# A change to a kernel

A Trainium2 kernel in raw Bass. Each change is traced through the code before it is run; then its result is given, and at the end why.

## The inputs

From the reference program:

~~~python
D_MODEL = 1024
BATCH = 1
SEQ = 1024
DEPTH = 2
DEC_BATCH = 8
DEC_SEQ = 4
PAST_LEN = 2048
PAGE_SIZE = 128
N_EVEN = (DEPTH + 1) // 2
N_ODD = DEPTH // 2
EPS = 1e-6
A_HEAD_DIM = 64
A_HEADS_PER_GROUP = 4
A_GROUPS = ((128, 1), (512, 4), (2048, 16))
A_N_GROUPS = len(A_GROUPS)
A_HEADS = A_N_GROUPS * A_HEADS_PER_GROUP
A_OUT = A_HEADS_PER_GROUP * A_HEAD_DIM
A_QKV = 3 * A_HEADS * A_HEAD_DIM
A_BLOCK = 128
A_SCALE = A_HEAD_DIM ** -0.5
N_BUCKETS = 32
BUCKET_MAX_DIST = 2048
B_HEAD_DIM = 64
B_HEADS = 12
B_WIDTH = B_HEADS * B_HEAD_DIM
DECAY_LORA = 64
AAA_LORA = 64
GATE_LORA = 160
B_COLS = 3 * B_WIDTH + DECAY_LORA + AAA_LORA + GATE_LORA
E_COLS = A_QKV + B_COLS
MIX_WIDTH = A_OUT + B_WIDTH
LNX_EPS = 64e-5
C_EXPAND = 128
C_HEADS = D_MODEL // C_EXPAND
C_FDIM = C_HEADS * C_EXPAND
C_VDIM_HEAD = D_MODEL // C_HEADS
C_COLS = 2 * C_FDIM + 2 * D_MODEL
C_CHUNK = 64
D_FF = 4 * D_MODEL
kernel_name = 'hybrid_dilated_rwkv7_hgrn2_step'
~~~

The reference program's inputs, by name, type and shape:

~~~text
x_prompt: float32 [1, 1024, 1024]
x_sample: float32 [8, 4, 1024]
cache_a0: float32 [1, 8, 128, 2, 4, 64]
cache_a1: float32 [1, 8, 512, 2, 4, 64]
cache_a2: float32 [1, 8, 2048, 2, 4, 64]
state_b_shift: float32 [1, 8, 2592]
state_b_wkv: float32 [1, 8, 12, 64, 64]
state_c: float32 [1, 8, 8, 128, 128]
rel_bias: float32 [32, 12]
norm_mix: float32 [2, 1024]
norm_mlp: float32 [2, 1024]
norm_final: float32 [1024]
e_w_in: float32 [1, 1024, 4896]
e_mu: float32 [1, 2592]
e_w0: float32 [1, 768]
e_w2: float32 [1, 64, 768]
e_a0: float32 [1, 768]
e_a2: float32 [1, 64, 768]
e_g2: float32 [1, 160, 768]
e_k_k: float32 [1, 768]
e_k_a: float32 [1, 768]
e_r_k: float32 [1, 12, 64]
e_lnx_w: float32 [1, 768]
e_lnx_b: float32 [1, 768]
e_w_out: float32 [1, 1024, 1024]
c_w_in: float32 [1, 1024, 4096]
c_lb_raw: float32 [2, 1024]
c_norm: float32 [1, 1024]
c_w_out: float32 [1, 1024, 1024]
mlp_up: float32 [2, 1024, 4096]
mlp_down: float32 [2, 4096, 1024]
~~~

## The kernel

This version passes the check below. Parts that the changes do not touch are left out, as marked.

~~~python
from contextlib import ExitStack, contextmanager
import numpy as np
import concourse.bass as bass
from concourse import mybir
F32 = mybir.dt.float32
F32R = mybir.dt.float32r
BF16 = mybir.dt.bfloat16
U8 = mybir.dt.uint8
ALU = mybir.AluOpType
ACT = mybir.ActivationFunctionType
AX = mybir.AxisListType
P = 128
D = 1024
KC = D // P
SEQ = 1024
NSEQ, DSEQ = 8, 4
NS = NSEQ * DSEQ
T = SEQ + NS
NT = 3
TC = T // NT
# ... lines 21 to 24 left out
        self.sem, self.known, self.count = sem, known, 0
# ... lines 26 to 29 left out
    def step(self, label=None):
        self.count += 1
        if label is not None:
            assert label not in self.inside or self.base is None, label
            if self.base is None:
                self.known[label] = (0, self.count, 0, 1)
            else:
                self.inside.append(label)
                self.known[label] = (self.base, self.count - self.base, self.known.get(label, (0, 0, 1, 1))[2],
                                     self.rounds)
        return 1
    @contextmanager
    def loop(self, engine, rounds, first=0):
# ... lines 43 to 55 left out
        self.steps = {name: Steps(ctx.enter_context(nc.semaphore(f"{name}_done")), known)
                      for name in ("pe", "act", "dve", "pool")}
        self.pe_done, self.act_done, self.dve_done, self.pool_done = (s.sem for s in self.steps.values())
    def value(self, label, i=None, lag=0):
        if label not in self.known:
            return 1
        base, place, per, rounds = self.known[label]
        if per == 0:
            return base + place
        if i is None:
            return base + (rounds - 1 - lag) * per + place
        if isinstance(i, int):
            return base + (i - lag) * per + place
        assert base + place - lag * per > 0 or base == 0, label
        return i * per + (base + place - lag * per)
    def sem(self, label):
        return self.steps[label.split(".")[0]].sem
    def at(self, label, i=None, lag=0):
        return self.sem(label), self.value(label, i, lag)
    def before(self, label, i=None):
# ... lines 76 to 82 left out
W_SLOTS = 3
# ... lines 84 to 88 left out
ARENA = CONST + 9216
# ... lines 90 to 93 left out
HALF, HALF_LOWER, MASKS = 21, 27, 28
VEC = {}
# ... lines 96 to 105 left out
class Kernel:
    def __init__(self, nc, ctx, io, known):
        self.nc, self.ctx, self.io = nc, ctx, io
        self.plan = Plan(nc, ctx, known)
# ... lines 110 to 121 left out
        self.ident = self.at("ident", [P, P], F32, o); o += 512
        self.ones = self.at("ones", [P, P], F32, o); o += 512
        self.half_ones = self.at("half_ones", [P, P], F32, o); o += 512
        self.masks = self.at("masks", [P, MASKS, P], U8, o); o += MASKS * P
        self.masks_in = self.at("masks_in", [P, MASKS, P], F32, ARENA + 57472)
        self.seq_mask = self.at("seq_mask", [2 * NS, NSEQ], F32, o); o += NSEQ * 4
        self.ident2 = self.at("ident2", [P, 64], F32, o); o += 256
        self.last_rows = self.at("last_rows", [P, 9 * 21], F32, o); o += 9 * 21 * 4
        self.one_less_ka = self.at("one_less_ka", [P, 6], F32, o); o += 24
        self.shift = self.at("shift", [P, 8 * 21], F32, o); o += 8 * 21 * 4
        assert o <= ARENA, o - ARENA
        self.x = self.at("x", [P, KC, T], F32, X_AT)
        self.psum = ctx.enter_context(nc.psum_tensor("psum", [P, 8, 512], F32))
# ... lines 135 to 137 left out
    def at(self, name, shape, dtype, offset):
        size = {F32: 4, F32R: 4, BF16: 2, U8: 1}[dtype]
        for n in shape[1:]:
            size *= n
        assert offset % 4 == 0 and offset + size <= 229368, (name, offset + size - 229368)
        return self.nc.alloc_sbuf_tensor_at(name, shape, dtype, offset=offset, align_bytes=4)
    def sem(self, name):
        if name not in self.dma_sems:
            self.dma_sems[name] = self.ctx.enter_context(self.nc.semaphore(name))
        return self.dma_sems[name]
    def column(self, name, c, lo=0, hi=P):
        n = VEC[name][0] + c
        return self.vec[lo:hi, n:n + 1]
    def level(self, n, w=None):
        mask = self.masks[:, HALF + n].rearrange("p (w t) -> p w t", w=2)
# ... lines 153 to 155 left out
    def near(self):
        return self.masks[:, HALF_LOWER, 0:64].unsqueeze(1).broadcast_to([P, 4, 64])
    def known_alias(self, name, label):
        self.plan.known[name] = self.plan.known[label]
        for s in self.plan.steps.values():
            if s.base is not None and label in s.inside:
                s.inside.append(name)
# ... lines 163 to 174 stand in the diff
        hi, lo = (w.rearrange("p k c -> p (k c)") for w in (slots or self.slots)[slot])
        pool.wait_ge(self.sem("w_loaded"), (n + 1) * 16)
        s = plan.steps["pool"]
        pool.tensor_tensor(hi, raw, self.zeros, ALU.add).then_inc(s.sem, s.step())
        pool.wait_ge(s.sem, n * 2 + self.pool_first + 1)
        pool.tensor_tensor(lo, raw, hi.bitcast(F32), ALU.subtract).then_inc(s.sem, s.step())
    def weight_ready(self, pe, n):
        pe.wait_ge(self.plan.steps["pool"].sem, (n + 1) * 2 + self.pool_first)
    def product(self, pe, slot, bank, c, acts=None, ks=range(KC), start=True, stop=True):
        out = self.psum[:, bank, 0:TC]
        cols = slice(c * TC, (c + 1) * TC)
        w_hi, w_lo = self.slots[slot]
        hi, lo = acts or self.acts[0]
        for k in ks:
            for m, (w, h) in enumerate(((w_hi, hi), (w_hi, lo), (w_lo, hi))):
                last = pe.matmul(out, w[:, k, :], h[:, k, cols], start=(start and k == ks[0] and m == 0),
                                 stop=(stop and k == ks[-1] and m == 2))
        return last
class Norm:
    STEPS, LATE = KC * NT, 12
    def __init__(self, K, name, gain, ready, free, act, scratch):
        self.K, self.n, self.gain, self.ready, self.free = K, name, gain, ready, free
        self.hi, self.lo = K.acts[act]
        self.sq = K.at(f"{name}_sq", [P, 4, TC], F32, scratch)
        self.acc = K.at(f"{name}_acc", [P, NT, TC], F32, scratch + 16 * TC)
        self.rstd = K.at(f"{name}_rstd", [P, NT, TC], F32, scratch + 28 * TC)
        self.h = K.at(f"{name}_h", [P, 4, TC], F32, scratch + 40 * TC)
    def cols(self, t):
        c = t // KC
        return slice(c * TC, (c + 1) * TC)
    def act_square(self, act, t):
        K, n, at = self.K, self.n, self.K.plan.at
        s = K.plan.steps["act"]
        c, k = divmod(t, KC)
        act.wait_ge(*self.ready(c, k))
        if t == 0:
            for label in self.free:
                act.wait_ge(*at(label))
        if k == 0:
            dst = self.acc[:, c]
        else:
            dst = self.sq[:, t % 4]
            if t >= 5:
                act.wait_ge(*at(f"dve.{n}.acc{t - 4 if (t - 4) % KC else t - 5}"))
        act.activation(dst, K.x[:, k, self.cols(t)], ACT.Square).then_inc(s.sem, s.step(f"act.{n}.sq{t}"))
    def act_root(self, act, c):
        K, n, at = self.K, self.n, self.K.plan.at
# ... lines 222 to 227 left out
    def act_high(self, act, t):
        K, n, at = self.K, self.n, self.K.plan.at
        s = K.plan.steps["act"]
        act.wait_ge(*at(f"dve.{n}.h{t}"))
        act.activation(self.hi[:, t % KC, self.cols(t)], self.h[:, t % 4], ACT.Copy).then_inc(s.sem, s.step(f"act.{n}.hi{t}"))
# ... lines 233 to 242 left out
    def dve_sum(self, dve, t):
        K, n, at = self.K, self.n, self.K.plan.at
# ... lines 245 to 248 left out
        dve.wait_ge(*at(f"act.{n}.sq{t}"))
        if k > 1:
            dve.wait_ge(*at(f"dve.{n}.acc{t - 1}"))
        dve.tensor_tensor(self.acc[:, c], self.acc[:, c], self.sq[:, t % 4], ALU.add).then_inc(s.sem, s.step(f"dve.{n}.acc{t}"))
    def dve_scale(self, dve, t):
        K, n, at = self.K, self.n, self.K.plan.at
# ... lines 255 to 257 left out
        if t >= 4:
            dve.wait_ge(*at(f"dve.{n}.lo{t - 4}"))
        dve.scalar_tensor_tensor(out=self.h[:, t % 4], in0=K.x[:, k, self.cols(t)], scalar=K.column(self.gain, k),
                                 in1=self.rstd[:, c], op0=ALU.mult, op1=ALU.mult).then_inc(s.sem, s.step(f"dve.{n}.h{t}"))
    def dve_low(self, dve, t):
        K, n, at = self.K, self.n, self.K.plan.at
        s = K.plan.steps["dve"]
        k, cols = t % KC, self.cols(t)
        dve.wait_ge(*at(f"act.{n}.hi{t}"))
        dve.tensor_tensor(self.lo[:, k, cols], self.h[:, t % 4], self.hi[:, k, cols].bitcast(F32), ALU.subtract)\
            .then_inc(s.sem, s.step(f"dve.{n}.lo{t}"))
# ... lines 269 to 277 left out
    def pe_sum(self, pe, c):
        K, n, at = self.K, self.n, self.K.plan.at
        s = K.plan.steps["pe"]
        pe.wait_ge(*at(f"dve.{n}.acc{KC * c + KC - 1}"))
        if c == 2:
            pe.wait_ge(*at(f"act.{n}.ln0"))
        pe.matmul(K.psum[:, 6 + c % 2, 0:TC], K.ones[:, :], self.acc[:, c], start=True, stop=True)\
            .then_inc(s.sem, s.step(f"pe.{n}.sum{c}"))
    def end(self):
        return f"dve.{self.n}.lo{self.STEPS - 1}"
# ... lines 288 to 313 stand in the diff
            if t >= a + 2:
                self.dve_low(dve, t - 2)
        self.dve_low(dve, b - 2)
        self.dve_low(dve, b - 1)
class FinalNorm(Norm):
    def __init__(self, K, name, gain, ready, free, act, scratch):
        super().__init__(K, name, gain, ready, free, act, scratch)
# ... lines 321 to 323 left out
    def dve_late(self, dve, t):
        K, n, at = self.K, self.n, self.K.plan.at
# ... lines 326 to 328 left out
        c, k = divmod(t, KC)
# ... lines 330 to 334 left out
    def store(self, sp):
        K, n = self.K, self.n
        for t in range(0, self.STEPS, 2):
            sp.wait_ge(*K.plan.at(f"dve.{n}.y{t + 1}"))
            sp.dma_start(K.io["y"][:, t % KC:t % KC + 2, self.cols(t)], self.y[:, t % 8:t % 8 + 2])\
                .then_inc(K.sem(f"y_stored{t // 2 % 4}"), 16)
        for b in range(4):
            sp.wait_ge(K.sem(f"y_stored{b}"), 3 * 16)
class Ahead:
    def __init__(self, K, name, gain, out, act):
        self.K, self.n, self.gain, self.out = K, name, gain, out
        self.hi, self.lo = K.acts[act]
        self.rstd = K.at(f"{name}_rstd", [P, NT, TC], F32, LEFT + 2 * W_TILE)
        self.sq = K.at(f"{name}_sq", [P, 2, TC], F32, LEFT + 2 * W_TILE + WIDE)
        self.acc = K.at(f"{name}_acc", [P, NT, TC], F32, LEFT + 2 * W_TILE + WIDE + 8 * TC)
    def act(self, act):
        K, n, at = self.K, self.n, self.K.plan.at
        s = K.plan.steps["act"]
        def square(k, c):
            m = NT * k + c
            if k == 0:
                dst = self.acc[:, c]
            else:
                dst = self.sq[:, m % 2]
                if m >= NT + 2:
                    act.wait_ge(*at(f"dve.{n}.acc{m - 2}"))
            act.activation(dst, K.x[:, k, c * TC:(c + 1) * TC], ACT.Square).then_inc(s.sem, s.step(f"act.{n}.sq{m}"))
# ... lines 362 to 383 left out
    def low(self, dve, k, c=None):
        K, n, at = self.K, self.n, self.K.plan.at
        s = K.plan.steps["dve"]
        cols = slice(0, T) if c is None else slice(c * TC, (c + 1) * TC)
        name = f"{k}" if c is None else f"{k}.{c}"
        dve.wait_ge(*at(f"act.{n}.hi{name}"))
        dve.scalar_tensor_tensor(out=self.lo[:, k, cols], in0=K.x[:, k, cols], scalar=K.column(self.gain, k),
                                 in1=self.hi[:, k, cols].bitcast(F32), op0=ALU.mult, op1=ALU.subtract)\
            .then_inc(s.sem, s.step(f"dve.{n}.lo{name}"))
    def add(self, dve, k):
        K, n, at = self.K, self.n, self.K.plan.at
        s = K.plan.steps["dve"]
        for c in range(NT):
            m = NT * k + c
            dve.wait_ge(*at(f"act.{n}.sq{m}"))
            if k > 1:
                dve.wait_ge(*at(f"dve.{n}.acc{m - NT}"))
# ... lines 401 to 416 left out
    def pe_sum(self, pe):
        K, n, at = self.K, self.n, self.K.plan.at
        s = K.plan.steps["pe"]
        pe.wait_ge(*at(f"dve.{n}.acc{NT * KC - 1}"))
        for c in range(NT):
            if c == 2:
                pe.wait_ge(*at(f"act.{n}.ln0"))
            pe.matmul(K.psum[:, 6 + c % 2, 0:TC], K.ones[:, :], self.acc[:, c], start=True, stop=True)\
                .then_inc(s.sem, s.step(f"pe.{n}.sum{c}"))
    def wait_chunk(self, pe, c):
        at = self.K.plan.at
        pe.wait_ge(*at(f"dve.{self.n}.lo{KC - 2}"))
        pe.wait_ge(*at(f"dve.{self.n}.lo{KC - 1}.{c}"))
class MLP:
    GROUPS, RING, CHUNKS = FF_TILES // 2, 6, 30
    def __init__(self, K, name, w0, norm, after, act):
        self.K, self.n, self.w0, self.norm, self.after = K, name, w0, norm, after
        self.hi, self.lo = K.acts[act]
# ... lines 435 to 492 left out
        K, n, plan = self.K, self.n, self.K.plan
# ... lines 494 to 539 left out
    def act(self, act):
        K, n, plan = self.K, self.n, self.K.plan
        s = plan.steps["act"]
        def do(section, p, what, g, i, chunk):
# ... lines 544 to 561 left out
            for m in range(2 * NT):
# ... lines 563 to 565 left out
                if m >= 2:
                    act.wait_ge(plan.dve_done, plan.value(f"dve.{here}.lo{(m - 2) // NT}.{(m - 2) % NT}", i))
# ... lines 568 to 572 left out
    def dve(self, dve):
        K, n, plan = self.K, self.n, self.K.plan
        s = plan.steps["dve"]
        def do(section, p, what, g, i, chunk):
            here = f"{n}.{section}{p}"
            if what == "up":
                def low(m):
# ... lines 580 to 583 left out
                    dve.tensor_tensor(self.u_lo[:, 2 * g + j, cols], self.u[:, m % 2],
                                      self.u_hi[:, 2 * g + j, cols].bitcast(F32), ALU.subtract)\
                        .then_inc(s.sem, s.step(f"dve.{here}.lo{j}.{c}"))
                for m in range(2 * NT):
# ... lines 588 to 590 left out
                    if section == "head" and j == 0:
                        dve.wait_ge(*plan.at(f"act.{self.norm.n}.rms{c}"))
# ... lines 593 to 619 left out
    def ready(self, c, k):
        return self.K.plan.at(f"dve.{self.n}.tail2.add{k}.{c}")
# ... lines 622 to 640 left out
        K = self.K
# ... lines 642 to 650 left out
class Setup:
    def act(self, act, K):
        io, plan = K.io, K.plan
# ... lines 654 to 663 stand in the diff
        act.wait_ge(plan.dve_done, plan.value("dve.setup.shift"))
        act.activation(K.derived[:, 32:48], K.derived[:, 32:48], ACT.Exp).then_inc(s.sem, s.step("act.setup.exp"))
    def dve(self, dve, K):
        plan = K.plan
        s = plan.steps["dve"]
        d = K.derived
        dve.memset(K.ones[:, :], 1.0).then_inc(s.sem, s.step())
        dve.memset(d[:, 0:1], EPS).then_inc(s.sem, s.step())
        dve.memset(d[:, 1:2], 0.0).then_inc(s.sem, s.step("dve.setup.zero"))
        dve.wait_ge(K.sem("vec_loaded"), 16)
    def dve_masks(self, dve, K):
        plan = K.plan
        s = plan.steps["dve"]
        d = K.derived
        dve.wait_ge(K.sem("constants_loaded"), 6 * 16)
        dve.tensor_copy(K.masks[:], K.masks_in[:]).then_inc(s.sem, s.step("dve.setup.masks"))
        lo, hi = (K.vec[:, VEC[n][0]:VEC[n][0] + KC] for n in ("lb0", "lb1"))
        dve.tensor_tensor(d[:, 48:56], lo, hi, ALU.max).then_inc(s.sem, s.step("dve.setup.max"))
        dve.wait_ge(plan.dve_done, plan.value("dve.setup.max"))
        dve.tensor_tensor(d[:, 32:40], lo, d[:, 48:56], ALU.subtract).then_inc(s.sem, s.step())
        dve.tensor_tensor(d[:, 40:48], hi, d[:, 48:56], ALU.subtract).then_inc(s.sem, s.step("dve.setup.shift"))
        dve.wait_ge(plan.act_done, plan.value("act.setup.exp"))
        dve.tensor_tensor(d[:, 48:56], d[:, 32:40], d[:, 40:48], ALU.add).then_inc(s.sem, s.step("dve.setup.sum"))
        dve.wait_ge(plan.dve_done, plan.value("dve.setup.sum"))
        dve.reciprocal(d[:, 56:64], d[:, 48:56]).then_inc(s.sem, s.step("dve.setup.rec"))
        dve.wait_ge(plan.dve_done, plan.value("dve.setup.rec"))
        dve.tensor_tensor(d[:, 8:16], d[:, 40:48], d[:, 56:64], ALU.mult).then_inc(s.sem, s.step("dve.setup.lb"))
        dve.wait_ge(plan.dve_done, plan.value("dve.setup.lb"))
        dve.tensor_scalar(d[:, 16:24], d[:, 8:16], -1.0, 1.0, ALU.mult, ALU.add)\
            .then_inc(s.sem, s.step("dve.setup.end"))
HEADS_A, HD, WINDOW = 4, 64, 128
DILATION = (1, 4, 16)
# ... lines 696 to 698 left out
REL = 3 * P - 1
def unit(ap, u):
    return ap[:, u * P:(u + 1) * P]
class MixA:
    def __init__(self, K, w0, norm, low_rank):
        self.K, self.w0, self.norm, self.low_rank = K, w0, norm, low_rank
# ... lines 705 to 716 left out
        self.rel = put("rel", 76160, [4, 3, REL])
# ... lines 718 to 722 left out
    def bank(self, g, j):
        return j % 6 if g == 0 else j % 3
# ... lines 725 to 734 left out
    def bias_pe(self, pe):
        K, plan = self.K, self.K.plan
# ... lines 737 to 740 left out
        last.then_inc(plan.steps["pe"].sem, plan.steps["pe"].step("pe.A.rel"))
    def bias_dve(self, dve):
        K, plan = self.K, self.K.plan
        dve.wait_ge(plan.pe_done, plan.value("pe.A.rel"))
        dve.wait_ge(K.sem("rel_loaded"), 48)
        for g in range(3):
            dve.tensor_tensor(self.rel[:, g], self.rel[:, g], K.psum[0:4, 3 + g, 0:REL], ALU.add)\
                .then_inc(plan.steps["dve"].sem, plan.steps["dve"].step(f"dve.A.rel{g}"))
    def bias_act(self, act):
        K, plan = self.K, self.K.plan
        loaded = K.sem("rel_loaded")
# ... lines 752 to 759 stand in the diff
                      bass.AP(rel.tensor, rel.offset, [[0, P], [4 * REL, 3], [1, 4 * REL]])).then_inc(K.sem("rel_stored"), 16)
    def bias_load(self, act, g):
        K = self.K
        rows = K.io["bias_rows"]
        src = bass.AP(rows.tensor, rows.offset + g * P * 4 * REL + P - 1,
                      [[4 * REL - 1, P], [REL, HEADS_A], [1, 2 * P]])
        act.dma_start(self.bias[:], src).then_inc(K.sem("bias_loaded"), 16)
    def project(self, pe, g, j):
        K, plan = self.K, self.K.plan
# ... lines 769 to 778 stand in the diff
        elif g:
# ... lines 780 to 786 stand in the diff
        n, c = self.order(g)[j]
        if g == 2 and j == 0:
            act.wait_ge(K.sem("kv_stored0"), 64)
        act.wait_ge(plan.pe_done, plan.value(f"pe.A{g}.in{n}.{c}"))
        qkv = self.qkv[g % 2]
        r, prompt, bank = DILATION[g], min(SEQ - c * TC, TC), self.bank(g, j)
        dst = qkv[:, n, 0:SEQ].rearrange("p (c i) -> p i c", c=r)[:, c * TC // r:(c * TC + prompt) // r]
        ins = act.activation(dst, ps[:, bank, 0:prompt].rearrange("p (i c) -> p i c", c=r), ACT.Copy)
        if prompt < TC:
            ins = act.activation(qkv[:, n, SEQ:T], ps[:, bank, prompt:TC], ACT.Copy)
# ... lines 797 to 799 left out
            act.dma_start(K.io["kv"][g, n - 2], qkv[:, n]).then_inc(K.sem(f"kv_stored{g}"), 16)
    def pe(self, pe, samples):
        K, plan, ps = self.K, self.K.plan, self.K.psum
# ... lines 803 to 810 stand in the diff
                nonlocal count
                for _ in range(next(places)):
                    if g < 2:
# ... lines 814 to 817 left out
            for u in range(0, NB, 2):
# ... lines 819 to 824 left out
                for k in range(2):
                    for n in range(2):
                        last = pe.transpose(ps[:, b, (2 * k + n) * P:(2 * k + n + 1) * P],
                                            unit(qkv[:, 4 + n], u + k), K.ident[:, :])
# ... lines 829 to 891 left out
        for b in range(NB):
            pe.wait_ge(plan.dve_done, plan.value(f"dve.A.out{b // 4}"))
            bank = 3 + b % 4
# ... lines 895 to 901 left out
    def act(self, act, samples):
        K, plan, ps = self.K, self.K.plan, self.K.psum
# ... lines 904 to 909 left out
        for g in range(3):
# ... lines 911 to 924 left out
            for kind in range(3):
                act.wait_ge(plan.pe_done, plan.value(f"pe.A{g}.row{kind}"))
                dst, size = (self.kv_rows[:, kind - 1, g], NS) if kind else (self.q_rows[:, g], 2 * NS)
# ... lines 928 to 998 left out
    def dve(self, dve, samples):
        K, plan, ps = self.K, self.K.plan, self.K.psum
        s = plan.steps["dve"]
        for g in range(3):
            og = self.og[g]
            dve.wait_ge(K.sem("bias_loaded"), 16 * (g + 1))
            if g == 2:
                dve.memset(self.bias[64:P, :, P:P + 64], FAR).then_inc(s.sem, s.step("dve.A2.cut"))
                dve.wait_ge(plan.dve_done, plan.value("dve.A2.cut"))
            for u in range(NB):
                x = slice(P * self.halves(g, u)[0], 2 * P)
                dve.wait_ge(plan.pe_done, plan.value(f"pe.A{g}.s{u}"))
                if u >= 2:
                    dve.wait_ge(plan.pe_done, plan.value(f"pe.A{g}.pT{u - 2}"))
                elif g:
                    dve.wait_ge(plan.pe_done, plan.value(f"pe.A{g - 1}.pT{NB - 2 + u}"))
                for n in range(2):
                    dve.scalar_tensor_tensor(
                 out=self.s[:, u % 2, n::2, x],
                 in0=ps[:, 3 + n, :].rearrange("p (h x) -> p h x", h=2)[:, :, x], scalar=SCALE,
                 in1=self.bias[:, n::2, x], op0=ALU.mult, op1=ALU.add).then_inc(s.sem, s.step(f"dve.A{g}.s{u}.{n}"))
                dve.wait_ge(plan.dve_done, plan.value(f"dve.A{g}.s{u}.1"))
                dve.tensor_reduce(og[:, u, 260:264], self.s[:, u % 2, :, x], AX.X, ALU.max, negate=True)\
                    .then_inc(s.sem, s.step(f"dve.A{g}.max{u}"))
                if (g, u) == (2, 1):
                    samples.dve_query(dve)
                if g == 2 and u >= 3:
                    self.dve_near(dve, u - 3)
        samples.dve_scores(dve, 0)
        samples.dve_scores(dve, 1)
        self.dve_merge(dve)
# ... lines 1030 to 1042 left out
        K, plan, s = self.K, self.K.plan, self.K.plan.steps["dve"]
# ... lines 1044 to 1074 left out
        K, plan, s = self.K, self.K.plan, self.K.plan.steps["dve"]
# ... lines 1076 to 1097 left out
        K = self.K
# ... lines 1099 to 1102 left out
class SampleA:
# ... lines 1104 to 1106 left out
        self.K, self.rwkv = K, rwkv
# ... lines 1108 to 1138 left out
        io = self.K.io
        cut = slice(256 * part, 256 * part + 256)
# ... lines 1141 to 1149 left out
        for at, count, src in self.source(q, part):
            engine.dma_start(self.cache[slot][:, at:at + count], src).then_inc(self.K.sem(f"cache_loaded{slot}"), 16)
    def act_query(self, act):
        K = self.K
# ... lines 1154 to 1158 left out
        K, plan = self.K, self.K.plan
# ... lines 1160 to 1164 left out
    def act_new(self, act):
        K = self.K
        rows, rel = K.io["rows"], K.io["bias_rows"]
# ... lines 1168 to 1171 left out
        for kind, dst in ((1, self.kn), (2, self.vn)):
# ... lines 1173 to 1186 left out
        for kind, dst in ((0, self.kn), (1, self.vn)):
# ... lines 1188 to 1191 left out
        K, plan, ps = self.K, self.K.plan, self.K.psum
# ... lines 1193 to 1229 left out
        K, plan = self.K, self.K.plan
# ... lines 1231 to 1233 left out
        K, plan, ps = self.K, self.K.plan, self.K.psum
# ... lines 1235 to 1255 left out
    def dve(self, dve):
        K, plan, ps = self.K, self.K.plan, self.K.psum
# ... lines 1258 to 1290 left out
        for q in reversed(range(NSEQ)):
            dst = self.p[:, :, :, 2 * q * (q + 3):2 * q * (q + 3) + HEADS_A]
            src = ps[:, 4, 0:3 * P].rearrange("p (g t h) -> p g t h", g=3, h=HEADS_A)[:, :, DSEQ * q:DSEQ * q + DSEQ]
# ... lines 1294 to 1306 left out
        K, plan, ps = self.K, self.K.plan, self.K.psum
# ... lines 1308 to 1315 left out
        K, plan, ps = self.K, self.K.plan, self.K.psum
# ... lines 1317 to 1333 left out
        K, plan, ps = self.K, self.K.plan, self.K.psum
# ... lines 1335 to 1362 left out
        plan, ps = self.K.plan, self.K.psum
        s = plan.steps["pe"]
        for n, after in ((1, "on"), (0, "o")):
# ... lines 1366 to 1370 left out
class MixB:
# ... lines 1372 to 1376 left out
        self.K, self.w0 = K, w0
# ... lines 1378 to 1409 left out
        self.last = take("last", [P, NSEQ])
# ... lines 1411 to 1423 left out
        self.A = K.at("b_A", [P, 2, 4, P], F32, e_at + 3 * WIDE)
# ... lines 1425 to 1464 left out
        K, s = self.K, self.K.plan.steps["pe"]
# ... lines 1466 to 1469 left out
    def evacuate(self, act, i, n, c):
        K, ps, at = self.K, self.K.psum, self.K.plan.at
# ... lines 1472 to 1485 left out
        src = ps[:, self.unit_bank(i, n, c), 0:TC]
# ... lines 1487 to 1509 left out
        K, plan, ps = self.K, self.K.plan, self.K.psum
        s = plan.steps["pe"]
        B = self.banks
        at = plan.at
# ... lines 1514 to 1638 left out
        K, plan, ps, B = self.K, self.K.plan, self.K.psum, self.banks
        s, at, raw = plan.steps["pe"], self.K.plan.at, self.raw[i % 2]
        for x, src, after in (("a", self.e[0], "aT"), ("b", raw[0], "bT"), ("k", self.e[1], "kT"), ("v", self.rkv[2], "x2s")):
# ... lines 1642 to 1647 left out
        plan, ps, B = self.K.plan, self.K.psum, self.banks
        s, raw = plan.steps["pe"], self.raw[i % 2]
        aT, bT = self.e[0], raw[0]
        last = {}
# ... lines 1652 to 1673 left out
        plan, ps, B = self.K.plan, self.K.psum, self.banks
# ... lines 1675 to 1678 left out
        last = {}
# ... lines 1680 to 1687 left out
        plan, ps, B = self.K.plan, self.K.psum, self.banks
        s, at, raw = plan.steps["pe"], self.K.plan.at, self.raw[i % 2]
# ... lines 1690 to 1693 left out
        last = {}
# ... lines 1695 to 1702 left out
        plan, ps, B = self.K.plan, self.K.psum, self.banks
        s, at = plan.steps["pe"], self.K.plan.at
# ... lines 1705 to 1713 left out
        plan, ps, B = self.K.plan, self.K.psum, self.banks
        s, at = plan.steps["pe"], self.K.plan.at
# ... lines 1716 to 1725 left out
        plan, ps, B = self.K.plan, self.K.psum, self.banks
# ... lines 1727 to 1775 left out
    def pe_MN(self, pe, i, G):
# ... lines 1777 to 1779 left out
        bank = B.of(f"{i}.MN{G}")
# ... lines 1781 to 1878 left out
    def pe_sample_GW(self, pe, i):
# ... lines 1880 to 1884 left out
        bank = B.of(f"{i}.sGW")
# ... lines 1886 to 1931 left out
    def act(self, act, out):
# ... lines 1933 to 1936 left out
        def load_x(k):
            act.dma_start(K.x[:, k], K.io["x_in"][:, k]).then_inc(K.sem("x_loaded"), 16)
# ... lines 1939 to 2321 left out
    def dve_near(self, dve, i, G):
# ... lines 2323 to 2335 left out
        for e in range(2):
            bank = ps[:, B.of(f"{i}.LN{G}e{e}"), :]
# ... lines 2338 to 2340 left out
    def dve_score(self, dve, i, G, name, mask):
        K, plan, ps, B = self.K, self.K.plan, self.K.psum, self.banks
        s, at = plan.steps["dve"], self.K.plan.at
        dst = {"KA": self.KA, "RB": self.RB, "RK": self.RK}[name]
# ... lines 2345 to 2363 left out
    def dve_MN(self, dve, i, G):
        K, plan, ps, B = self.K, self.K.plan, self.K.psum, self.banks
        s, at = plan.steps["dve"], self.K.plan.at
        bank = ps[:, B.of(f"{i}.MN{G}"), :].rearrange("p (w j x) -> p w j x", w=2, j=4)
# ... lines 2368 to 2387 left out
    def dve_sample_scores(self, dve, i):
# ... lines 2389 to 2395 left out
        for e in range(2):
            bank = ps[0:NS, B.of(f"{i}.ssce{e}"), 0:5 * NS].rearrange("p (n t) -> p n t", n=5)
# ... lines 2398 to 2425 left out
class LowRank:
# ... lines 2427 to 2436 left out
    def evacuate(self, act, j):
# ... lines 2438 to 2444 left out
        src = ps[:, j % 2, 0:TC]
# ... lines 2446 to 2454 left out
    def act(self, act):
        K, plan, m = self.K, self.K.plan, self.m
        s = plan.steps["act"]
        act.wait_ge(plan.dve_done, plan.value("dve.low.x2"))
        act.activation(m.low[0:64], m.low[0:64], ACT.Tanh).then_inc(s.sem, s.step("act.low.tanh"))
        act.activation(m.g_hi[:], m.g_hi[:], ACT.Sigmoid).then_inc(s.sem, s.step("act.low.sig1"))
        act.activation(m.g_lo[:], m.g_lo[:], ACT.Sigmoid).then_inc(s.sem, s.step("act.low.end"))
    def dve(self, dve):
        K, plan, m = self.K, self.K.plan, self.m
        s = plan.steps["dve"]
        for n in range(3):
            dve.memset(m.raw[1][n][:, 0:1], 0.0).then_inc(s.sem, s.step())
            pads = m.raw[1][n][:, 1 + SEQ:].rearrange("p (q w) -> p q w", w=DSEQ + 1)[:, :, 0]
            dve.tensor_copy(pads, K.shift[:, 8 * (18 + n):8 * (19 + n)]).then_inc(s.sem, s.step())
        dve.memset(m.reset[:], 1.0).then_inc(s.sem, s.step("dve.low.ones"))
        dve.wait_ge(plan.dve_done, plan.value("dve.low.ones"))
        dve.memset(m.reset[:, 0:SEQ].rearrange("p (b t) -> p b t", t=P)[:, :, 0], 0.0).then_inc(s.sem, s.step())
        dve.memset(m.reset[:, SEQ:T].rearrange("p (q w) -> p q w", w=DSEQ)[:, :, 0], 0.0).then_inc(s.sem, s.step())
        o, ka = VEC["k_a"][0], VEC["k_a"][1]
        dve.tensor_scalar(K.one_less_ka[:, :], K.vec[:, o:o + ka], -1.0, 1.0, ALU.mult, ALU.add)\
            .then_inc(s.sem, s.step("dve.low.zero"))
        dve.wait_ge(plan.dve_done, plan.value("dve.low.zero"))
        for n in range(3):
            raw, x = m.raw[1][n], (m.low, m.g_hi, m.g_lo)[n]
            dve.wait_ge(plan.act_done, plan.value(f"act.low.in{n}.{NT - 1}"))
            mid = raw[:, 1 + SEQ:].rearrange("p (q w) -> p q w", w=DSEQ + 1)
            xs = x[:, SEQ:T].rearrange("p (q w) -> p q w", w=DSEQ)
            at = 9 * (18 + n)
            dve.tensor_copy(K.last_rows[:, at:at + 1], raw[:, SEQ:SEQ + 1]).then_inc(s.sem, s.step())
            dve.tensor_copy(K.last_rows[:, at + 1:at + 9], mid[:, :, DSEQ]).then_inc(s.sem, s.step())
            dve.tensor_tensor(x[:, 0:SEQ], raw[:, 0:SEQ], raw[:, 1:1 + SEQ], ALU.subtract).then_inc(s.sem, s.step())
            dve.tensor_tensor(xs, mid[:, :, 0:DSEQ], mid[:, :, 1:], ALU.subtract)\
                .then_inc(s.sem, s.step(f"dve.low.d{n}"))
            dve.wait_ge(plan.dve_done, plan.value(f"dve.low.d{n}"))
            mu = K.column("mu", 18 + n)
            dve.scalar_tensor_tensor(out=x[:, 0:SEQ], in0=x[:, 0:SEQ], scalar=mu, in1=raw[:, 1:1 + SEQ],
                                     op0=ALU.mult, op1=ALU.add).then_inc(s.sem, s.step())
            dve.scalar_tensor_tensor(out=xs, in0=xs, scalar=mu, in1=mid[:, :, 1:], op0=ALU.mult, op1=ALU.add)\
                .then_inc(s.sem, s.step(f"dve.low.x{n}"))
# ... lines 2494 to 2510 left out
class MixC:
    HEADS, READ = KC, 16
# ... lines 2513 to 2675 left out
    def act(self, act, out):
# ... lines 2677 to 2683 left out
        def evacuate(h, m):
# ... lines 2685 to 2687 left out
            dst = (self.q, self.sig, self.i, self.gates[h % 2])[n]
# ... lines 2689 to 2760 left out
    def dve(self, dve, out):
# ... lines 2762 to 2827 left out
        def gated(h):
            dve.wait_ge(*at(f"act.C.{h}.sq"))
            dst = self.o if h < self.HEADS - 1 else self.q
# ... lines 2831 to 2882 left out
class Project:
# ... lines 2884 to 2895 left out
    def act(self, act):
        K, n, at = self.K, self.n, self.K.plan.at
        s = K.plan.steps["act"]
        src, label = self.last
        for c in range(NT):
            cols = slice(c * TC, (c + 1) * TC)
            act.wait_ge(*at(label(c)))
            act.activation(self.hi[:, KC - 1, cols], src[:, cols], ACT.Copy).then_inc(s.sem, s.step(f"act.{n}.hi{c}"))
        if self.scaled:
            act.preload_act_table_set("natural_log_exp_and_others")
            for c in range(NT):
                cols = slice(c * TC, (c + 1) * TC)
                act.wait_ge(*at(f"pe.{n}.sum{c}"))
                act.activation(self.rstd[:, cols], K.psum[:, self.banks[3 + c][0], 0:TC], ACT.Ln, bias=K.derived[:, 0:1],
                               scale=1.0 / D).then_inc(s.sem, s.step(f"act.{n}.ln{c}"))
                act.wait_ge(*at(f"act.{n}.ln{c}"))
                act.activation(self.rstd[:, cols], self.rstd[:, cols], ACT.Exp, scale=-0.5)\
                    .then_inc(s.sem, s.step(f"act.{n}.rms{c}"))
    def dve_low(self, dve):
        K, n, at = self.K, self.n, self.K.plan.at
        s = K.plan.steps["dve"]
        src, label = self.last
# ... lines 2918 to 2922 left out
    def dve(self, dve, norm, x_ready=()):
        K, n, at = self.K, self.n, self.K.plan.at
        s = K.plan.steps["dve"]
        for sem, value in x_ready:
            dve.wait_ge(sem, value)
        for k in range(KC):
            for c in range(NT):
                cols = slice(c * TC, (c + 1) * TC)
                x, out = K.x[:, k, cols], K.psum[:, self.banks[(NT * k + c) % len(self.banks)][0], 0:TC]
                dve.wait_ge(*at(f"pe.{n}.out{k}.{c}"))
                if self.scaled:
                    if k == 0:
                        dve.wait_ge(*at(f"act.{n}.rms{c}"))
                    else:
                        dve.wait_ge(*at(f"dve.{n}.add{k - 1}.{c}"))
                    dve.tensor_tensor(self.tmp[:, cols], out, self.rstd[:, cols], ALU.mult)\
                        .then_inc(s.sem, s.step(f"dve.{n}.out{k}.{c}"))
                    dve.wait_ge(*at(f"dve.{n}.out{k}.{c}"))
                    out = self.tmp[:, cols]
                dve.tensor_tensor(x, x, out, ALU.add).then_inc(s.sem, s.step(f"dve.{n}.add{k}.{c}"))
                norm.dve_step(dve, k, c)
    def begin(self, pe, m):
# ... lines 2945 to 2950 left out
        bank, label = self.banks[m % len(self.banks)]
# ... lines 2952 to 2956 left out
    def complete(self, pe, m):
# ... lines 2958 to 2960 left out
        if k == 0:
            pe.wait_ge(*at(f"dve.{n}.lo{c}"))
        K.product(pe, k % 2, self.banks[m % len(self.banks)][0], c, (self.hi, self.lo), range(KC - 1, KC), start=False)\
            .then_inc(s.sem, s.step(f"pe.{n}.out{k}.{c}"))
    def pe_sum(self, pe):
        K, n, at = self.K, self.n, self.K.plan.at
        s = K.plan.steps["pe"]
        acc, label = self.acc
        for c in range(NT):
            bank, free = self.banks[3 + c]
            pe.wait_ge(*at(label))
            pe.wait_ge(*at(free))
            pe.matmul(K.psum[:, bank, 0:TC], K.ones[:, :], acc[:, c * TC:(c + 1) * TC], start=True, stop=True)\
                .then_inc(s.sem, s.step(f"pe.{n}.sum{c}"))
            self.banks[3 + c] = (bank, f"act.{n}.ln{c}")
# ... lines 2976 to 2981 left out
    def pool(self, pool, before):
        K, n = self.K, self.n
        split, zeros = K.sem(f"{n}_split"), K.derived[:, 1:2].broadcast_to([P, T])
        for k in range(KC):
            pool.wait_ge(*K.plan.at(f"pe.{n}.out{k - 2}.{NT - 1}" if k >= 2 else before[k]))
            K.split_weight(pool, self.w0 + k, k % 2)
            if k == 1:
                for j in range(KC - 1):
# ... lines 2990 to 2993 left out
                    pool.tensor_tensor(self.lo[:, j], raw, self.hi[:, j].bitcast(F32), ALU.subtract).then_inc(split, 1)
# ... lines 2995 to 3005 left out
def program(nc, io, known):
    with ExitStack() as ctx:
        K = Kernel(nc, ctx, io, known)
        setup = Setup()
        norm_mix0 = FirstNorm(K, "nm0", "norm_mix0", lambda c, k: (K.sem(f"x_in{c}"), 16), [], 0, ARENA + 37632)
# ... lines 3011 to 3013 left out
        attention = MixA(K, 0, norm_mix0, low_rank)
        sample_attention = SampleA(K, attention, rwkv)
# ... lines 3016 to 3019 left out
        norm_mix1 = Norm(K, "nm1", "norm_mix1", lambda c, k: mlp0.ready(c, k), ["pe.ff0.tail0.up1.2"], 1, ACT_HI + 8 * WIDE)
# ... lines 3021 to 3024 left out
        out1 = Project(K, "out1", w0, "c_o", 1, hgrn.tail_banks(), (hgrn.q, lambda c: f"dve.C.{KC - 1}.gated"),
                       (hgrn.acc, f"dve.C.{KC - 1}.acc"))
        norm_mlp1 = Ahead(K, "nf1", "norm_mlp1", "out1", 0)
        w0 += TILES_OUT
        final = FinalNorm(K, "end", "norm_final", lambda c, k: mlp1.ready(c, k), ["pe.ff1.tail0.up1.2"], 0, ACT_HI)
        mlp1 = MLP(K, "ff1", w0, norm_mlp1, final, 0)
        w0 += TILES_MLP
        tiles = w0
# ... lines 3033 to 3039 stand in the diff
        @block.gpsimd
        def _(pool):
            K.plan.steps["pool"].begin(pool)
            pool.wait_ge(K.plan.dve_done, K.plan.value("dve.setup.zero"))
            attention.pool(pool)
# ... lines 3045 to 3050 left out
            mlp1.pool(pool, [f"pe.out1.out{KC - 2 + j}.{NT - 1}" for j in range(2)])
        @block.scalar
        def _(act):
# ... lines 3054 to 3060 stand in the diff
            low_rank.act(act)
            sample_attention.act_end(act)
# ... lines 3063 to 3071 left out
            act.wait_ge(K.sem("b_prompt_state_stored"), rwkv.PAIRS * 16)
            act.wait_ge(K.sem("b_state_stored"), rwkv.PAIRS * 16)
        @block.vector
# ... lines 3075 to 3082 stand in the diff
            low_rank.dve(dve)
            sample_attention.dve_end(dve)
            rwkv.dve(dve)
# ... lines 3086 to 3088 left out
            hgrn.dve(dve, out1)
            out1.dve(dve, norm_mlp1)
            mlp1.dve(dve)
# ... lines 3092 to 3099 stand in the diff
            rwkv.pe(pe, out0)
            out0.pe(pe)
            mlp0.pe(pe)
# ... lines 3103 to 3105 left out
            final.pe_sum(pe, 2)
def build(nc, known):
    io = {name: nc.dram_tensor(name, shape, dtype, kind="ExternalInput").ap() for name, shape, dtype in INPUTS}
    for name, shape in OUTPUTS:
        io[name] = nc.dram_tensor(name, shape, F32, kind="ExternalOutput").ap()
    for name, shape in SCRATCH:
        io[name] = nc.dram_tensor(name, shape, F32, kind="Internal").ap()
# ... lines 3113 to 3135 left out
def constants():
    f = np.float32
    s, t = np.arange(P)[:, None], np.arange(P)[None]
    masks = np.zeros((P, MASKS, P), f)
# ... lines 3140 to 3160 left out
def lay_out(a):
# ... lines 3162 to 3174 left out
    shift = repeated(a["state_b_shift"][0]).reshape(NSEQ, 21, P).transpose(2, 1, 0).reshape(P, -1)
# ... lines 3176 to 3212 left out
~~~

## The check

Each version is built for the chip and then run in the instruction-level simulator with its race detector on. The run must end, and the outputs must be finite and agree with the reference within bounds. A version can fail by a data race, a semaphore race, a deadlock, NaN or inf, wrong values, a read of memory that it has not written, or a refusal by the build. The simulator fills memory that was never written with NaN and refuses most reads of bytes that still belong to an earlier tile.

## Change 1, to the kernel above

~~~diff
--- before.py
+++ after.py
@@ -163,12 +163,11 @@
     def load_weight(self, sp, n, i=None):
         if not isinstance(n, int) or n > 0:
             sp.wait_ge(self.plan.steps["pool"].sem, n * 2 + self.pool_first)
-        if isinstance(n, int) and n == 0:
-            for c in range(NT):
-                cols = slice(c * TC, (c + 1) * TC)
-                sp.dma_start(self.x[:, :, cols], self.io["x_in"][:, :, cols]).then_inc(self.sem(f"x_in{c}"), 16)
         sp.dma_start(self.w_raw[:, :], self.io["weights"][bass.ds(n, 1)].rearrange("o p w -> (o p) w"))\
             .then_inc(self.sem("w_loaded"), 16)
+    def load_x(self, sp, c):
+        cols = slice(c * TC, (c + 1) * TC)
+        sp.dma_start(self.x[:, :, cols], self.io["x_in"][:, :, cols]).then_inc(self.sem(f"x_in{c}"), 16)
     def split_weight(self, pool, n, slot, slots=None):
         plan = self.plan
         raw = self.w_raw[:, :]
@@ -288,26 +287,64 @@
     def wait_chunk(self, pe, c):
         pe.wait_ge(*self.K.plan.at(f"dve.{self.n}.lo{KC * (c + 1) - 1}"))
 class FirstNorm(Norm):
-    def act(self, act):
+    def first(self, k):
+        return self.sq[:, k] if k < 4 else self.acc[:, 0] if k == 4 else self.h[:, k - 5]
+    def act_square(self, act, t):
+        K, n, at = self.K, self.n, self.K.plan.at
+        s = K.plan.steps["act"]
+        c, k = divmod(t, KC)
+        act.wait_ge(*self.ready(c, k))
+        dst = self.sq[:, t % 4] if k else self.acc[:, c]
+        if k and t >= 13:
+            act.wait_ge(*at(f"dve.{n}.acc{t - 4 if (t - 4) % KC else t - 5}"))
+        act.activation(dst, K.x[:, k, self.cols(t)], ACT.Square).then_inc(s.sem, s.step(f"act.{n}.sq{t}"))
+    def act_first(self, act):
+        K, n = self.K, self.n
+        s = K.plan.steps["act"]
         act.preload_act_table_set("natural_log_exp_and_others")
-        for t in range(12):
-            self.act_square(act, t)
+        act.wait_ge(*self.ready(0, 0))
+        for k in range(KC):
+            act.activation(self.first(k), K.x[:, k, 0:TC], ACT.Square).then_inc(s.sem, s.step(f"act.{n}.sq{k}"))
         self.act_root(act, 0)
-        for t in range(8):
+        for t in range(4):
             self.act_high(act, t)
-        for t in range(12, 24):
+        for t in range(4, 8):
+            self.act_high(act, t)
+            self.act_square(act, t + 4)
+        self.act_square(act, 12)
+    def act_rest(self, act):
+        for t in range(13, 16):
             self.act_square(act, t)
         self.act_root(act, 1)
+        for t in range(8, 12):
+            self.act_high(act, t)
+        for t in range(12, 16):
+            self.act_high(act, t)
+            self.act_square(act, t + 4)
+        for t in range(20, 24):
+            self.act_square(act, t)
         self.act_root(act, 2)
-        for t in range(8, 24):
+        for t in range(16, 24):
             self.act_high(act, t)
-    def dve(self, dve):
-        for t in range(12):
+    def pe_first(self, pe):
+        K, n, at = self.K, self.n, self.K.plan.at
+        s = K.plan.steps["pe"]
+        pe.wait_ge(*at("dve.setup.zero"))
+        for k in range(KC):
+            pe.wait_ge(*at(f"act.{n}.sq{k}"))
+            last = pe.matmul(K.psum[:, 6, 0:TC], K.ones[:, :], self.first(k), start=(k == 0), stop=(k == KC - 1))
+        last.then_inc(s.sem, s.step(f"pe.{n}.sum0"))
+    def wait_row(self, pe, t):
+        pe.wait_ge(*self.K.plan.at(f"dve.{self.n}.lo{t}"))
+    def dve_first(self, dve):
+        self.dve_part(dve, 0, 8)
+    def dve_rest(self, dve):
+        for t in range(8, 16):
             self.dve_sum(dve, t)
-        self.dve_part(dve, 0, 8)
-        for t in range(12, 24):
+        self.dve_part(dve, 8, 16)
+        for t in range(16, 24):
             self.dve_sum(dve, t)
-        self.dve_part(dve, 8, 24)
+        self.dve_part(dve, 16, 24)
     def dve_part(self, dve, a, b):
         for t in range(a, b):
             self.dve_scale(dve, t)
@@ -654,10 +691,11 @@
         s = plan.steps["act"]
         loaded = K.sem("constants_loaded")
         act.dma_start(K.vec[:], io["vec"]).then_inc(K.sem("vec_loaded"), 16)
-        for dst, src in ((K.ident, "ident"), (K.half_ones, "half_ones"), (K.masks_in, "masks"),
-                         (K.seq_mask, "seq_mask"), (K.ident2, "ident2"),
-                         (K.shift, "shift_in")):
+        for dst, src in ((K.ident, "ident"), (K.half_ones, "half_ones"), (K.seq_mask, "seq_mask"),
+                         (K.ident2, "ident2"), (K.shift, "shift_in")):
             act.dma_start(dst[:], io[src]).then_inc(loaded, 16)
+    def act_masks(self, act, K):
+        act.dma_start(K.masks_in[:], K.io["masks"]).then_inc(K.sem("constants_loaded"), 16)
     def act_exp(self, act, K):
         plan = K.plan
         s = plan.steps["act"]
@@ -752,8 +790,12 @@
         act.dma_start(self.rel_in[:], K.io["rel_bias"]).then_inc(loaded, 16)
         act.dma_start(self.onehot[:], K.io["onehot"]).then_inc(loaded, 16)
         act.dma_start(self.rel[:], K.io["outside"]).then_inc(loaded, 16)
+    def bias_store(self, act):
+        K, plan = self.K, self.K.plan
         act.wait_ge(plan.dve_done, plan.value("dve.A.rel2"))
         act.dma_start(K.io["rel_rows"].rearrange("g h m -> h g m"), self.rel[:]).then_inc(K.sem("rel_stored"), 16)
+    def bias_spread(self, act):
+        K = self.K
         act.wait_ge(K.sem("rel_stored"), 16)
         rel, rows = K.io["rel_rows"], K.io["bias_rows"]
         act.dma_start(bass.AP(rows.tensor, rows.offset, [[4 * REL, P], [P * 4 * REL, 3], [1, 4 * REL]]),
@@ -769,10 +811,10 @@
         s = plan.steps["pe"]
         n, c = self.order(g)[j]
         w = 6 * g + n
-        if g == 0 and n == 0:
-            self.norm.wait_chunk(pe, c)
         if c == 0:
             K.weight_ready(pe, self.w0 + w)
+        if g == 0 and 3 <= j < 6:
+            pe.wait_ge(plan.dve_done, plan.value(f"dve.A.rel{j - 3}"))
         if g == 0 and j >= 6:
             nn, cc = self.order(0)[j - 6]
             pe.wait_ge(plan.act_done, plan.value(f"act.A0.in{nn}.{cc}"))
@@ -780,7 +822,13 @@
             gg, jj = (g, j - 3) if j >= 3 else (g - 1, (12 if g == 1 else 15) + j)
             nn, cc = self.order(gg)[jj]
             pe.wait_ge(plan.act_done, plan.value(f"act.A{gg}.in{nn}.{cc}"))
-        K.product(pe, w % W_SLOTS, self.bank(g, j), c).then_inc(s.sem, s.step(f"pe.A{g}.in{n}.{c}"))
+        if g == 0 and n == 0:
+            for k in range(KC):
+                self.norm.wait_row(pe, KC * c + k)
+                last = K.product(pe, w % W_SLOTS, self.bank(g, j), c, ks=range(k, k + 1), start=(k == 0), stop=(k == KC - 1))
+        else:
+            last = K.product(pe, w % W_SLOTS, self.bank(g, j), c)
+        last.then_inc(s.sem, s.step(f"pe.A{g}.in{n}.{c}"))
     def evacuate(self, act, g, j):
         K, plan, ps = self.K, self.K.plan, self.K.psum
         s = plan.steps["act"]
@@ -803,8 +851,8 @@
         s = plan.steps["pe"]
         for j in range(18):
             self.project(pe, 0, j)
-            if j < 2:
-                self.norm.pe_sum(pe, 1 + j)
+            if j in (1, 4):
+                self.norm.pe_sum(pe, 1 + j // 3)
         for g in range(3):
             qkv, count, places = self.qkv[g % 2], 0, iter(self.places(g))
             def ahead():
@@ -3033,7 +3081,10 @@
         block = ctx.enter_context(nc.Block())
         @block.sync
         def _(sp):
+            K.load_x(sp, 0)
             K.load_weight(sp, 0)
+            for c in range(1, NT):
+                K.load_x(sp, c)
             with sp.Fori(1, tiles) as n:
                 K.load_weight(sp, n)
             final.store(sp)
@@ -3054,7 +3105,11 @@
             K.plan.steps["act"].begin(act)
             setup.act(act, K)
             attention.bias_act(act)
-            norm_mix0.act(act)
+            norm_mix0.act_first(act)
+            setup.act_masks(act, K)
+            attention.bias_store(act)
+            norm_mix0.act_rest(act)
+            attention.bias_spread(act)
             setup.act_exp(act, K)
             attention.act(act, sample_attention)
             sample_attention.act(act)
@@ -3075,8 +3130,9 @@
         def _(dve):
             K.plan.steps["dve"].begin(dve)
             setup.dve(dve, K)
+            norm_mix0.dve_first(dve)
             attention.bias_dve(dve)
-            norm_mix0.dve(dve)
+            norm_mix0.dve_rest(dve)
             setup.dve_masks(dve, K)
             attention.dve(dve, sample_attention)
             sample_attention.dve(dve)
@@ -3092,8 +3148,8 @@
         @block.tensor
         def _(pe):
             K.plan.steps["pe"].begin(pe)
+            norm_mix0.pe_first(pe)
             attention.bias_pe(pe)
-            norm_mix0.pe_sum(pe, 0)
             attention.pe(pe, sample_attention)
             sample_attention.pe(pe)
             sample_attention.pe_end(pe)
~~~

### Trace

1. The diff, in order.
 - `load_weight` loses the x DMAs. `load_x(sp, c)` gains them on sems `x_in{c}`.
 - `FirstNorm` gains `first`, its own `act_square`, `act_first`/`act_rest`, `pe_first` (bank 6), `wait_row` and `dve_first`/`dve_rest`.
 - `Setup` splits the masks DMA into `act_masks` (sem `constants_loaded`).
 - `bias_act` splits into load, `bias_store` and `bias_spread`.
 - `project` waits per row and gains a wait on `dve.A.rel{j-3}` for banks 3 to 5.
 - `MixA.pe` moves `pe_sum(1)` and `pe_sum(2)` to after j=1 and j=4.
 - The sync, scalar, vector and tensor blocks are reordered.

2. x and weight loads. Sync now issues x0, weight 0, x1, x2, then the loop. Each x chunk keeps its own semaphore, reaching 16 once. The Trainium skill page on DMA advises one semaphore per in-flight slot; that holds for the x chunks here. Weight 0 has no wait and needs none. `ready(c, k)` is still `x_in{c}` at 16.

3. `first(k)`: k=0..3 go to `sq[0..3]`, k=4 to `acc[:,0]`, k=5..7 to `h[0..2]`. These are eight distinct blocks of [P, 352]. Scratch runs to 56*352 = 19712 bytes, so ARENA+37632 ends at ARENA+57344, below `masks_in` at +57472.

4. `pe_first` reads them, each after `act.nm0.sq{k}`, with `start=(k == 0)` and `stop=(k == 7)`. The operand `K.ones` is memset by DVE; `dve.setup.zero` is the third DVE step and `ones` the first, and the wait covers it. Moving and stationary operands are fp32, as in the former sum. Only the last matmul increments `sum0`. No other matmul intervenes in bank 6.

5. Can anything overwrite those squares before the matmuls read them? On ACT, `act_square(8)` onward follows `act_root(0)`, whose lines are left out, but it consumes bank 6 and so must follow `sum0`. On DVE, `dve_scale(0)` writes `h[0]` using `rstd[:,0]`, which depends on that root. `h[0..2]` are therefore free by then. The EPS bias reaches ACT through PE's wait on `setup.zero`, which is later than the EPS memset.

6. Square ring afterwards. t=8 writes `acc[:,1]`; t=9,10,11,12 write sq slots 1,2,3,0, whose former contents were read by `sum0`. t=13 waits `acc9`, t=14 `acc10`, t=15 `acc11`. t=16 writes `acc[:,2]`. t=17 waits `acc13`, t=19 `acc15`. For t=20, 16 % 8 = 0, so it waits `acc15`, which covers slot 0's last reader `acc12`. t=21 waits `acc17` and t=23 `acc19`. No wait names a missing `acc1..acc7`, nor `acc8` or `acc16`.

7. `h` ring: `dve_part(0,8)`, `(8,16)` and `(16,24)` each finish their lows; t=8 waits `lo4`, which itself waited `hi4`. Sound.

8. ACT against DVE across the parts. ACT: squares 0-7, root 0, highs 0-7 with squares 8-11, square 12, masks DMA, `bias_store`. DVE: `dve_first` needs highs 0-7, which ACT issues without waiting for bias. Then `bias_dve` needs `pe.A.rel`, which PE issues straight after `pe_first`. `bias_store` waits `rel2`, which therefore arrives. DVE sums 9-15 need squares 13-15 from `act_rest`; ACT square 13 needs `acc9`, which needs only square 9. No cycle.
 Next, ACT root 1 needs `sum1`; highs 8-15 meet DVE part (8,16); squares 16-19 have their slots by `acc13..15`. Squares 21-23 need `acc17..19`, which DVE issues after its lows 8-15, all of whose highs ACT has already issued. Root 2 needs `sum2`.

9. PE order: does `sum1` after j=1 or `sum2` after j=4 close a cycle? `order` is left out. If it were weight-major, j=1 would be (0,1), waiting on `lo8` before `sum1`: a deadlock. The former code decides this: its ACT ran `act_root(2)` before `act_high(8)`, and PE issued `sum2` only after j=1. With (0,1) at j=1, `wait_chunk(1)` would have needed highs that stood behind `sum2`, so the passing code would have hung. Hence j=1 is not chunk 1 of weight 0.

10. Two interleaved weights would put (0,2) at j=4, before `sum2`; three would put chunk 1 at j=3..5 and chunk 2 at j=6..8. `W_SLOTS = 3` and the spacing `1 + j // 3` fit three. Under that order `sum1` (after j=1) precedes j=3, and `sum2` (after j=4) precedes j=6. j=3 waits rows 8-15, which need root 1 only, because ACT now does highs 8-15 before root 2. `sum2` needs `acc23`, which follows from step 8, and bank 6 after `ln0`. Products j=0..5 need no evacuation; j=6 waits `act.A0.in` of j=0, which ACT reaches after `act_rest`, itself satisfied by then. The exact order stays unseen.

11. Bank conflicts. `bias_pe` fills banks 3, 4, 5; DVE reads them in `bias_dve`; j=3,4,5 overwrite banks 3,4,5. The added waits on `rel0`, `rel1`, `rel2` match one to one. The j=0..2 products use banks 0..2, and the sums use 6 and 7, so there is no shared bank.

12. Row products: `ks=range(k, k+1)` gives `start` on k=0, m=0 and `stop` on k=7, m=2. `lo{t}` waited on `hi{t}`, so both halves are ready. Weights 1 and 2 of the same chunk follow j=0 on the in-order PE queue.

13. Masks: `constants_loaded` counts 5 + 1 DMAs, 96, matching `6 * 16`. The sixth is issued on ACT before anything there that depends on masks. `masks_in` ends at ARENA+71808.

14. Formerly ACT's norm squares could not start before `dve.A.rel2`; that ordering is gone. Could `rel_in` or `onehot` share bytes with the norm scratch? Their offsets are left out; `rel` is put at 76160 within an unseen base, so this cannot be settled. `bias_spread` keeps the wait on `rel_stored` at 16, with the spread's increment coming after it.

15. Forecast: the added waits answer each reordering. The riskiest new access is the squares parked in `h[0..2]`, closed by `dve_scale` needing the root that follows `sum0`. What remains open is the unseen `order` (a deadlock) and the unseen offsets (a race); the printed lines favour a pass.

Verdict before the run: it passes the check (chance of passing: 80 in 100).

### Result

The version passed the check. It also gave the right result on a Trainium2 chip.

## Why change 1 passed

A near version deadlocked:

~~~text
DeadlockException: Deadlock detected!
simulate(): machine quiescent with 43 timeline(s) still parked — deadlock:
  core 0 I-1171: parked on SemWait { wait: SyncWait { sync_type: semaphore, id: 103, ant_name: Some("dve_done"), wait_mode: sem_ge_imm, wait_value: Some(279), wait_reg: None }, receive_overhead_ns: 8 }
  core 0 I-282: parked on SemWait { wait: SyncWait { sync_type: semaphore, id: 101, ant_name: Some("pe_done"), wait_mode: sem_ge_imm, wait_value: Some(267), wait_reg: None }, receive_overhead_ns: 8 }
[cut]
~~~

From that version to this one:

~~~diff
--- before.py
+++ after.py
@@ -290,4 +290,13 @@
     def first(self, k):
         return self.sq[:, k] if k < 4 else self.acc[:, 0] if k == 4 else self.h[:, k - 5]
+    def act_square(self, act, t):
+        K, n, at = self.K, self.n, self.K.plan.at
+        s = K.plan.steps["act"]
+        c, k = divmod(t, KC)
+        act.wait_ge(*self.ready(c, k))
+        dst = self.sq[:, t % 4] if k else self.acc[:, c]
+        if k and t >= 13:
+            act.wait_ge(*at(f"dve.{n}.acc{t - 4 if (t - 4) % KC else t - 5}"))
+        act.activation(dst, K.x[:, k, self.cols(t)], ACT.Square).then_inc(s.sem, s.step(f"act.{n}.sq{t}"))
     def act_first(self, act):
         K, n = self.K, self.n
@@ -302,7 +311,9 @@
         for t in range(4, 8):
             self.act_high(act, t)
-            self.act_square(act, 2 * t)
-            self.act_square(act, 2 * t + 1)
+            self.act_square(act, t + 4)
+        self.act_square(act, 12)
     def act_rest(self, act):
+        for t in range(13, 16):
+            self.act_square(act, t)
         self.act_root(act, 1)
         for t in range(8, 12):
@@ -310,6 +321,7 @@
         for t in range(12, 16):
             self.act_high(act, t)
-            self.act_square(act, 2 * t - 8)
-            self.act_square(act, 2 * t - 7)
+            self.act_square(act, t + 4)
+        for t in range(20, 24):
+            self.act_square(act, t)
         self.act_root(act, 2)
         for t in range(16, 24):
~~~

The easiest place to break is the cycle between ACT and DVE around square 13. It reuses a slot of `sq`, so it waits for `dve.nm0.acc9`. DVE issues `acc9` only after `dve_first`, whose last `dve_low` waits for `act.nm0.hi7`, and after `bias_dve`. Square 13 must therefore stand behind `hi7` on ACT.

In this version `act_first` pairs highs 4 to 7 with squares 8 to 11 (`self.act_square(act, t + 4)`), then issues square 12, which waits for no sum. Square 13 is left to `act_rest`. The second round has the same shape: square 21 waits for `acc17`, behind `dve_part(dve, 8, 16)`, and now follows `hi15`.

The near version issued `2 * t` and `2 * t + 1` after each high. At t=6 that puts square 13 before `hi7`: ACT waits for `acc9`, and DVE waits for `hi7`. Its second loop would put square 21 before `hi15` (not run).

Of the message's printed waits, `dve_done` at 279 is the one for `acc9`, the 23rd step on `dve_done` after the head start of 256; `pe_done` at 267 is not of the blocked pair, and `hi7` is counted on `act_done`. The rest of the message is cut, so the other half of the pair is read from the code: the printed order of the near version's ACT and DVE queues closes the cycle. The rule comes from the code: a wait may not stand on its queue before the instruction its producer needs.

The trace in hindsight. The forecast was right. Step 8 decided it, by walking the ACT and DVE orders.

One statement in it is false: "acc9, which needs only square 9". `acc9` also adds to `acc[:,1]`, written by square 8, and follows `dve_first` on DVE, so it needs highs 0 to 7 and `bias_dve` too. That dependency is what deadlocked the near version; here `hi7` precedes square 13, so "No cycle" still holds. Step 15 named `h[0..2]` as the riskiest access and passed over this placement.

Steps 5, 9, 10, 11 and 14 rested in part on left-out lines: `act_root`, `order`, the body of `bias_pe`, and the offsets of `rel_in` and `onehot`. For this build the pass settles the doubts of steps 10 and 14: no deadlock from the order, no reported race.

To carry over. When work of a later chunk is interleaved into an earlier chunk's loop on one engine, check that each slot-reuse wait stands behind every instruction that its producer's queue must see first, here `hi7` before the wait for `acc9`.
